# A change to a kernel

A Trainium2 kernel in Tile. Each change is traced through the code before it is run; then its result is given, and at the end why.

## The inputs

From the reference program:

~~~python
D_MODEL = 1024
BATCH = 1
SEQ = 2048
DEPTH = 2
DEC_BATCH = 1
DEC_SEQ = 32
PAST_LEN = 512
CHUNK = 64
HEAD_DIM = 64
ATTN_SCALE = HEAD_DIM ** -0.5
POOL_WINDOWS = (2, 4, 8, 16)
N_POOL_GROUPS = 4
C_POOL = D_MODEL // 2
POOL_GROUP = C_POOL // N_POOL_GROUPS
POOL_PAD = 15
SWA_HEADS = (D_MODEL // 2) // HEAD_DIM
SWA_KV_HEADS = 2
SWA_REP = SWA_HEADS // SWA_KV_HEADS
WINDOW = 128
SWA_NB = WINDOW // CHUNK
MIX_AB = C_POOL + SWA_HEADS * HEAD_DIM
AB_IN = MIX_AB + 2 * SWA_KV_HEADS * HEAD_DIM + MIX_AB
FOX_HEADS = D_MODEL // HEAD_DIM
MIX_C = FOX_HEADS * HEAD_DIM
C_IN = 4 * MIX_C + FOX_HEADS
QBLK = 128
FORGET_BIAS_INIT = 3.0
NORM_EPS = 1e-6
NEG_INF = -1e30
F32 = jnp.float32
kernel_name = 'chunk_causal_pool_swa_fox_hybrid_step'
_drawn_inputs = setup_inputs
def setup_inputs(seed: int = 0) -> dict:
    key = jax.random.key(seed)
    ks = jax.random.split(key, 24)
    nrm = lambda i, shape: jax.random.normal(ks[i], shape, F32)
    return {
        'x_prompt': nrm(0, (BATCH, SEQ, D_MODEL)),
        'x_sample': nrm(1, (DEC_BATCH, DEC_SEQ, D_MODEL)),
        'state_pool': nrm(2, (DEC_BATCH, POOL_PAD, C_POOL)),
        'cache_swa_k': nrm(3, (DEC_BATCH, WINDOW, SWA_KV_HEADS, HEAD_DIM)),
        'cache_swa_v': nrm(4, (DEC_BATCH, WINDOW, SWA_KV_HEADS, HEAD_DIM)),
        'cache_fox_k': nrm(5, (DEC_BATCH, PAST_LEN, FOX_HEADS, HEAD_DIM)),
        'cache_fox_v': nrm(6, (DEC_BATCH, PAST_LEN, FOX_HEADS, HEAD_DIM)),
        'cache_fox_logf': jax.nn.log_sigmoid(FORGET_BIAS_INIT + nrm(7, (DEC_BATCH, PAST_LEN, FOX_HEADS))),
        'norm0_g': 1.0 + 0.02 * nrm(8, (D_MODEL,)),
        'w_in0': nrm(9, (D_MODEL, AB_IN)) * D_MODEL ** -0.5,
        'w_pool': nrm(10, (N_POOL_GROUPS, POOL_GROUP, POOL_GROUP)) * POOL_GROUP ** -0.5,
        'pool_scale': 1.0 + 0.1 * nrm(11, (C_POOL,)),
        'swa_qn_g': 1.0 + 0.02 * nrm(12, (HEAD_DIM,)),
        'swa_kn_g': 1.0 + 0.02 * nrm(13, (HEAD_DIM,)),
        'swa_sinks': 0.5 * nrm(14, (SWA_HEADS,)),
        'w_out0': nrm(15, (MIX_AB, D_MODEL)) * MIX_AB ** -0.5,
        'norm1_g': 1.0 + 0.02 * nrm(16, (D_MODEL,)),
        'w_in1': nrm(17, (D_MODEL, C_IN)) * D_MODEL ** -0.5,
        'b_forget': FORGET_BIAS_INIT + 0.5 * nrm(18, (FOX_HEADS,)),
        'fox_qn_g': 1.0 + 0.02 * nrm(19, (HEAD_DIM,)),
        'fox_kn_g': 1.0 + 0.02 * nrm(20, (HEAD_DIM,)),
        'w_out1': nrm(21, (MIX_C, D_MODEL)) * MIX_C ** -0.5,
    }
def setup_inputs(seed=0):
    import zlib
    import numpy as np
    out = dict(_drawn_inputs(seed))
    spreads = {}
    factors = {'cache_fox_logf': 12.244,
     'norm0_g': 2.927,
     'swa_qn_g': 8.0,
     'swa_kn_g': 2.806,
     'swa_sinks': 64.0,
     'norm1_g': 2.798,
     'fox_qn_g': 8.0,
     'fox_kn_g': 2.944}
    for name, (base, spread) in spreads.items():
        noise = np.random.default_rng([zlib.crc32(name.encode()), seed]).standard_normal(out[name].shape)
        drawn = base * np.exp(spread * noise) if base else spread * noise
        out[name] = __import__('jax').numpy.asarray(drawn.astype(out[name].dtype))
    for name, factor in factors.items():
        out[name] = (out[name] * factor).astype(out[name].dtype)
    return out
~~~

## The kernel

This version passes the check below. Parts that the changes do not touch are left out, as marked.

~~~python
from contextlib import ExitStack
import concourse.bass as bass
import concourse.tile as tile
from concourse import mybir
from concourse.masks import make_identity
from concourse._compat import with_exitstack
F32 = mybir.dt.float32
F32R = mybir.dt.float32r
BF16 = mybir.dt.bfloat16
AF = mybir.ActivationFunctionType
ALU = mybir.AluOpType
AX = mybir.AxisListType
PSUM = bass.MemoryType.PSUM
P = 128
D = 1024
KT = D // P
NTOK = 2048
NS = 32
NALL = NTOK + NS
NT = NTOK // P
# ... lines 21 to 23 left out
HD = 64
PAST = 512
WIN = 128
# ... lines 27 to 31 left out
CW = 256
def f32(ap):
    return ap.bitcast(F32)
@with_exitstack
def hybrid_step_kernel(ctx: ExitStack, tc: tile.TileContext, *args):
    nc = tc.nc
    (x_prompt, x_sample, state_pool, cache_swa_k, cache_swa_v, cache_fox_k, cache_fox_v, cache_fox_logf,
     norm0_g, w_in0, w_pool, pool_scale, swa_qn_g, swa_kn_g, swa_sinks, w_out0,
     norm1_g, w_in1, b_forget, fox_qn_g, fox_kn_g, w_out1,
     yp, ys, pool_p, pool_s, swk_p, swv_p, swk_s, swv_s, fk_p, fv_p, fl_p, fk_s, fv_s, fl_s) = args
    xp = x_prompt.rearrange("o t d -> (o t) d")
    xs = x_sample.rearrange("o t d -> (o t) d")
    ypo = yp.rearrange("o t d -> (o t) d")
    yso = ys.rearrange("o t d -> (o t) d")
    fkp = fk_p.rearrange("o t h d -> (o t) (h d)")
    fvp = fv_p.rearrange("o t h d -> (o t) (h d)")
    fks = fk_s.rearrange("o t h d -> (o t) (h d)")
    fvs = fv_s.rearrange("o t h d -> (o t) (h d)")
    def pool_of(**kw):
# ... lines 51 to 59 stand in the diff
    h1T = dram([D, NALL], "h1T")
    q1 = dram([NS, D], "q1")
    k1 = dram([NS, D], "k1")
    v1 = dram([NS, D], "v1")
    qT = dram([16, 2, HD, NTOK], "qT")
    kT = dram([16, 2, HD, NTOK], "kT")
    vH = dram([NTOK, 16, 2 * HD], "vH")
    sg1T = dram([D, NALL], "sg1T")
    m1T = dram([D, NALL], "m1T")
    cT = dram([256, P], "cT")
    cS = dram([80, P], "cS")
    const = ctx.enter_context(pool_of(name="const", bufs=1))
    small = ctx.enter_context(pool_of(name="small", bufs=4))
# ... lines 73 to 78 left out
    ident = ctile([P, P], "ident")
    make_identity(nc, ident)
    identb = ctile([P, P], "identb", BF16)
    nc.vector.tensor_copy(identb, ident)
    maskb = ctile([P, P], "maskb", BF16)
    with pool_of(name="setup", bufs=1) as setup:
# ... lines 85 to 89 left out
    gqs = load_bcast(swa_qn_g, HD, "gqs")
    gks = load_bcast(swa_kn_g, HD, "gks")
    gqf = load_bcast(fox_qn_g, HD, "gqf")
    gkf = load_bcast(fox_kn_g, HD, "gkf")
    for t in (gqs, gqf):
        nc.vector.tensor_scalar_mul(t, t, -(HD ** -0.5))
# ... lines 96 to 100 left out
    fpre = ctile([P, NT, 16], "fpre")
    fpre_s = ctile([NS, 16], "fpre_s")
    mhs = ctile([P, KT, 2 * NS], "mhs", F32R)
    def rstd_of(ss, np_, n, count):
        v = small.tile([P, n], F32, name="rv", tag=f"rv{n}")[:np_]
        r = small.tile([P, n], F32, name="rr", tag=f"rr{n}")[:np_]
        t = small.tile([P, n], F32, name="rt", tag=f"rt{n}")[:np_]
# ... lines 108 to 114 left out
    def split(hi, lo, src, eng_hi, eng_lo):
        if eng_hi is nc.scalar:
            nc.scalar.copy(hi, src)
        else:
            eng_hi.tensor_copy(hi, src)
        eng_lo.tensor_tensor(out=lo, in0=src, in1=f32(hi), op=ALU.subtract)
    pending = []
    def store(dst, src, eng=None):
        pending.append((dst, src, eng or nc.sync))
    def flush(n=0):
        while len(pending) > n:
            dst, src, eng = pending.pop(0)
            eng.dma_start(dst, src)
    class Proj:
        def __init__(self, es, w, tagp, cw, side):
# ... lines 130 to 135 stand in the diff
            self.hs = self.hp.tile([P, KT, 2 * NS], F32R, name="hs", tag="hs")
        def at(self, which, tok, n):
            for (c0, w), t in zip(PIECES, self.h):
                if c0 <= tok and tok + n <= c0 + w:
                    return t[:, which, :, tok - c0:tok - c0 + n]
        def norm(self, xprompt, xsample, g):
            with pool_of(name="norm", bufs=1) as npool:
                gB = npool.tile([P, D], F32, name="gB", tag="gB")
                nc.sync.dma_start(gB, g.unsqueeze(0).to_broadcast([P, D]))
                for t in range(NT + 1):
                    n = P if t < NT else NS
                    xt = npool.tile([P, D], F32, name="xt", tag="xt", bufs=3)[:n]
                    nc.sync.dma_start(xt, xprompt[t * P:(t + 1) * P, :] if t < NT else xsample)
                    pst = self.pt.tile([P, KT, P], F32, name="hps", tag="hps")
                    ss = small.tile([P, 1], F32, name="ss", tag="ss")[:n]
                    nc.scalar.activation(self.at(1, t * P, n) if n == P else pst[:n], xt.rearrange(
                        "p (k t) -> p k t", k=KT), AF.Square, accum_out=ss)
# ... lines 153 to 160 left out
                    for kt in range(KT):
                        nc.tensor.transpose(ps[:, kt, :], hn[:, kt * P:(kt + 1) * P], ident[:n, :n])
                    hi = self.at(0, t * P, n)
                    lo = self.at(1, t * P, n)
                    nc.scalar.copy(hi, ps)
                    nc.vector.tensor_tensor(out=lo, in0=ps, in1=f32(hi), op=ALU.subtract)
                    if t == NT:
                        nc.scalar.copy(self.hs[:, :, 0:NS], f32(hi))
                        nc.scalar.copy(self.hs[:, :, NS:2 * NS], f32(lo))
        def load(self, srcT):
            with pool_of(name="hload", bufs=3) as lp:
                for c0, n in [(c0, P) for c0 in range(0, NTOK, P)] + [(NTOK, NS)]:
                    st = lp.tile([P, KT, P], F32, name="hst", tag="hst")[:, :, :n]
# ... lines 174 to 176 left out
                    split(hi, lo, st, nc.scalar, nc.vector)
                    if c0 == NTOK:
                        nc.scalar.copy(self.hs[:, :, 0:NS], f32(hi))
                        nc.scalar.copy(self.hs[:, :, NS:2 * NS], f32(lo))
        def weights(self, cols, fast=False):
            width = sum(n for _, n in cols)
            hi = self.wp.tile([P, KT, self.cw], F32R, name="whi", tag="whi")[:, :, :width]
            lo = self.wp.tile([P, KT, self.cw], F32R, name="wlo", tag="wlo")[:, :, :width]
            for k in range(KT):
                st = self.wp.tile([P, self.cw], F32, name="wst", tag="wst", bufs=3)[:, :width]
# ... lines 187 to 190 left out
                if fast:
                    split(hi[:, k], lo[:, k], st, nc.scalar, nc.vector)
                else:
                    split(hi[:, k], lo[:, k], st, nc.gpsimd, nc.gpsimd)
            return hi, lo
        def prefetch(self, plan, fast=False):
            self.plan = [list(c) for c in plan]
            self.ahead = self.weights(self.plan.pop(0), fast)
        def next_weights(self):
            cur = self.ahead
            self.ahead = self.weights(self.plan.pop(0)) if self.plan else None
            return cur
        def token_major(self, cols, evac, evac_s):
            whi, wlo = self.next_weights()
            width = sum(n for _, n in cols)
            per = 2 if 2 * width <= 512 else 1
            for t0 in range(0, NT, per):
                ps = self.pm.tile([P, 512], F32, name="pm", tag="pm")[:, :per * width].rearrange(
                    "p (t c) -> p t c", t=per)
                for j in range(per):
                    hi, lo = (self.at(k, (t0 + j) * P, P) for k in range(2))
                    i = 0
                    for kt in range(KT):
                        for a, b in ((hi, whi), (hi, wlo), (lo, whi)):
                            nc.tensor.matmul(ps[:, j, :], a[:, kt, :], b[:, kt, :], start=(i == 0),
                                             stop=(i == 3 * KT - 1))
                            i += 1
                had = len(pending)
                evac(ps, t0, per)
                flush(len(pending) - had)
            ps = self.pm.tile([P, 512], F32, name="pm", tag="pm")[:2 * NS, :width]
            i = 0
            for kt in range(KT):
# ... lines 224 to 230 stand in the diff
            flush()
        def col_chunk(self, whi, wlo, c, tch):
            c0, n = PIECES[tch]
            hi, lo = (self.at(k, c0, n) for k in range(2))
            ps = self.pm.tile([P, 512], F32, name="pm", tag="pm")[:, :n]
            i = 0
            for kt in range(KT):
                for a, b in ((whi, hi), (whi, lo), (wlo, hi)):
# ... lines 239 to 256 stand in the diff
        pj.pm = es.enter_context(pool_of(name="apm", bufs=4, space=PSUM))
        ev_es = ExitStack()
        pj.ev = ev_es.enter_context(pool_of(name="ae", bufs=2))
        wpl_hi = pj.hp.tile([P, 4, P], F32R, name="wpl_hi", tag="wpl_hi")
        wpl_lo = pj.hp.tile([P, 4, P], F32R, name="wpl_lo", tag="wpl_lo")
        spT = pj.hp.tile([P, 4, PAD], F32, name="spT", tag="spT")
        invc = pj.hp.tile([P, PAD], F32, name="invc", tag="invc")
        pj.prefetch([[(1024, 256)]] + [[(512 + c * CW, CW)] for c in range(2)]
# ... lines 265 to 288 stand in the diff
        for j in range(PAD):
            nc.gpsimd.memset(invc[:, j:j + 1], 1.0 / (j + 1))
        with pool_of(name="plw", bufs=1) as plw:
            wst = plw.tile([P, 4, P], F32, name="wst4", tag="wst4")
            nc.sync.dma_start(wst, w_pool.rearrange("g c d -> c g d"))
            split(wpl_hi, wpl_lo, wst, nc.gpsimd, nc.gpsimd)
            sp = plw.tile([PAD, 512], F32, name="sp", tag="sp")
            nc.sync.dma_start(sp, state_pool.rearrange("o t c -> (o t) c"))
            spp = pj.pt.tile([P, KT, P], F32, name="hps", tag="hps")
            for g in range(4):
                nc.tensor.transpose(spp[:, g, :PAD], sp[:, g * P:(g + 1) * P], ident[:PAD, :PAD])
            nc.vector.tensor_copy(spT, spp[:, 0:4, :PAD])
        nc.sync.dma_start(swk_s.rearrange("o t h d -> (o t) (h d)")[0:WIN - NS, :],
# ... lines 302 to 324 stand in the diff
                    flush()
                    store(sg0T[r0:r0 + P, c0:c0 + n], sg)
        for g, win in enumerate(WINDOWS):
            whi, wlo = pj.next_weights()
            prev = None
            for tch in range(NTC):
                last = tch == NTC - 1
                c0, nall = PIECES[tch]
                psu = pj.col_chunk(whi, wlo, 0, tch)
# ... lines 334 to 337 left out
                else:
                    nc.vector.tensor_copy(ext[:, 0:PAD], prev[:, PIECES[tch - 1][1]:][:, :PAD])
                nc.scalar.copy(ext[:, PAD:PAD + npr], psu[:, :npr])
                psg = pj.col_chunk(whi, wlo, P, tch)
# ... lines 342 to 346 left out
                if last:
                    exs = pe.tile([P, PAD + NS], F32, name="exs", tag="exs", bufs=1)
                    nc.vector.tensor_copy(exs[:, 0:PAD], spT[:, g, :])
                    nc.scalar.copy(exs[:, PAD:], psu[:, npr:])
                    segs.append((exs, NS, npr))
                for e, n, at in segs:
# ... lines 353 to 364 left out
                    if tch == 0:
# ... lines 366 to 370 left out
                    split(dh[:, at:at + n], dl[:, at:at + n], df, nc.vector, nc.vector)
                    if last:
                        tp = pj.pm.tile([P, 512], F32, name="pm", tag="pm")
                        nc.tensor.transpose(tp[:PAD, 0:P], e[:, n:PAD + n], ident)
# ... lines 375 to 378 left out
                psw = pj.pm.tile([P, 512], F32, name="pm", tag="pm")[:, :nall]
# ... lines 380 to 384 left out
                flush()
                store(m0T[g * P:(g + 1) * P, c0:c0 + nall], mx, nc.scalar if g == 3 else nc.sync)
                prev = ext
        flush()
    def load_out_weights(pool, wl, w):
        hi = pool.tile([P, KT, D], F32R, name="wohi", tag="wohi", bufs=1)
        lo = pool.tile([P, KT, D], F32R, name="wolo", tag="wolo", bufs=1)
        for kt in range(KT):
            st = wl.tile([P, D], F32, name="xr", tag="xr")
            nc.sync.dma_start(st, w[kt * P:(kt + 1) * P, :])
            split(hi[:, kt], lo[:, kt], st, nc.scalar, nc.vector)
        return hi, lo
    def out_proj(pp, pool, lhs, whi, wlo, xres, dst, n, eng):
        for half in range(2):
            cs = slice(half * 512, (half + 1) * 512)
            ps = pp.tile([P, 512], F32, name="po", tag="po")
            i = 0
            if n == P:
                hi, lo = lhs
                for kt in range(KT):
                    for a, b in ((hi, whi), (hi, wlo), (lo, whi)):
                        nc.tensor.matmul(ps, a[:, kt, :], b[:, kt, cs], start=(i == 0), stop=(i == 3 * KT - 1))
                        i += 1
            else:
                for kt in range(KT):
                    for b in (whi, wlo):
                        nc.tensor.matmul(ps[:2 * NS], lhs[:, kt, :], b[:, kt, cs], start=(i == 0),
                                         stop=(i == 2 * KT - 1))
                        i += 1
                t = pool.tile([NS, 512], F32, name="pos", tag="pos", bufs=1)
                nc.scalar.copy(t, ps[NS:2 * NS, :])
# ... lines 416 to 418 left out
    with ExitStack() as es:
        wk = es.enter_context(pool_of(name="b1", bufs=2))
        wm = es.enter_context(pool_of(name="b2", bufs=2))
        bp = es.enter_context(pool_of(name="b3", bufs=1))
        wl = es.enter_context(pool_of(name="b4", bufs=2))
        p_t = es.enter_context(pool_of(name="bpt", bufs=2, space=PSUM))
        p_s = es.enter_context(pool_of(name="bps", bufs=2, space=PSUM))
        p_a = es.enter_context(pool_of(name="bpa", bufs=2, space=PSUM))
        p_o = es.enter_context(pool_of(name="bpo", bufs=2, space=PSUM))
        rel = wk.tile([P, 2 * P], F32, name="rel", tag="rel", bufs=1)
        nc.gpsimd.iota(rel, pattern=[[-1, 2 * P]], base=P, channel_multiplier=1,
                       allow_small_or_imprecise_dtypes=True)
        nc.vector.scalar_tensor_tensor(out=rel, in0=rel, scalar=-1.0, in1=rel, op0=ALU.mult, op1=ALU.max)
        bias = wk.tile([P, 8, 2 * P], F32, name="bias", tag="bias", bufs=1)
        for h in range(8):
# ... lines 434 to 440 stand in the diff
        def prep_k(ksrc, vsrc, n, kdst, vdst):
            kf = wk.tile([P, P], F32, name="kf", tag="kf")[:n]
            nc.sync.dma_start(kf, ksrc)
            kh = wk.tile([P, 2, 3 * HD], F32R, name="kh", tag="kh")[:n]
            kf3 = kf.rearrange("p (h d) -> p h d", d=HD)
            split(kh[:, :, 0:HD], kh[:, :, HD:P], kf3, nc.gpsimd, nc.gpsimd)
            nc.gpsimd.tensor_copy(kh[:, :, P:], kf3)
            pt = p_t.tile([P, 4, P], F32, name="pt", tag="pt")[:, :, :n]
            for kv in range(2):
                for a in range(2):
                    nc.tensor.transpose(pt[:, 2 * kv + a, :],
                                        f32(kh[:, kv, a * HD:a * HD + P]), ident[:n, :n])
            nc.scalar.copy(kdst, pt)
            vf = wk.tile([P, 2, HD], F32, name="vf", tag="vf")[:n]
            nc.sync.dma_start(vf, vsrc.rearrange("t (h d) -> t h d", d=HD))
            split(vdst[:, :, 0:HD], vdst[:, :, HD:P], vf, nc.gpsimd, nc.gpsimd)
        class Tile:
            pass
        def stage_load(t):
            o = Tile()
            o.t = t
# ... lines 462 to 490 stand in the diff
            for g in range(2):
                pt = p_t.tile([P, 4, P], F32, name="pt", tag="pt")[:, :, :nq]
                for j in range(4):
                    nc.tensor.transpose(pt[:, j, :], f32(qh[:, 4 * g + j, :]), ident[:nq, :nq])
                nc.scalar.copy(o.qs[:, 4 * g:4 * g + 4, :], pt)
            return o
        def stage_scores(o):
            nq, nk = o.nq, o.nk
            pr = wk.tile([P, 8, 256], F32, name="pr", tag="pr")[:nq, :, :nk]
            mn = small.tile([P, 8], F32, name="mn", tag="mn")[:nq]
            sm = small.tile([P, 8], F32, name="sm", tag="sm")[:nq]
            es_ = small.tile([P, 8], F32, name="es_", tag="es_")[:nq]
            for h2 in range(4):
                ps = p_s.tile([P, 2, 256], F32, name="ps", tag="ps")[:nq, :, :nk]
                for j in range(2):
                    h = 2 * h2 + j
                    kv = h // 4
                    nc.tensor.matmul(ps[:, j, :], o.qs[:, h, :], o.keys[2 * kv], start=True, stop=False)
                    nc.tensor.matmul(ps[:, j, :], o.qs[:, h, :], o.keys[2 * kv + 1], start=False, stop=True)
                    nc.vector.tensor_tensor_reduce(out=pr[:, h, :], in0=ps[:, j, :], in1=o.bt[:nq, h, :], scale=1.0,
                                                   scalar=nsink[:nq, h:h + 1], op0=ALU.add, op1=ALU.min,
                                                   accum_out=mn[:, h:h + 1])
                    nc.scalar.activation(pr[:, h, :], pr[:, h, :], AF.Exp, bias=mn[:, h:h + 1], scale=-1.0,
                                         accum_out=sm[:, h:h + 1])
            nc.vector.tensor_tensor(out=es_, in0=mn, in1=nsink[:nq], op=ALU.subtract)
# ... lines 516 to 521 left out
        def stage_values(o):
            nq, r0 = o.nq, o.r0
            sg = wm.tile([P, 4, P], F32, name="sg", tag="sg")[:, :, :nq]
            nc.sync.dma_start(sg, sg0T[:, r0:r0 + nq].rearrange("(k p) t -> p k t", p=P))
            mp = wm.tile([P, 4, P], F32, name="mp", tag="mp", bufs=1)[:, :, :nq]
            nc.sync.dma_start(mp, m0T[:, r0:r0 + nq].rearrange("(k p) t -> p k t", p=P))
            mh = wl.tile([P, KT, P], F32R, name="mh", tag="mh")
            ml = wl.tile([P, KT, P], F32R, name="ml", tag="ml")
            if nq == P:
# ... lines 531 to 535 left out
            split(hi[:, 0:4], lo[:, 0:4], mp, nc.gpsimd, nc.gpsimd)
            mix = wm.tile([P, 4, P], F32, name="mix", tag="mix")[:, :, :nq]
            for g in range(2):
                pa = p_a.tile([P, 4, P], F32, name="pa", tag="pa")[:, :, :nq]
                off = 0
                for bi, (nb, vv) in enumerate(o.blocks):
                    pt = p_t.tile([P, 4, P], F32, name="pt", tag="pt")[:nb, :, :nq]
                    for j in range(4):
                        nc.tensor.transpose(pt[:, j, :], o.pr[:, 4 * g + j, off:off + nb], ident[:nq, :nq])
                    ph = wm.tile([P, 4, P], F32R, name="ph", tag="ph")[:nb, :, :nq]
                    pl = wm.tile([P, 4, P], F32R, name="pl", tag="pl")[:nb, :, :nq]
                    split(ph, pl, pt, nc.scalar, nc.vector)
                    nc.tensor.matmul(pa, vv[:, g, :], ph, start=(bi == 0), stop=False)
                    nc.tensor.matmul(pa, vv[:, g, :], pl, start=False, stop=(bi == len(o.blocks) - 1))
# ... lines 550 to 552 left out
                nc.scalar.copy(tmp[0:64], pe[64:128, 0])
                nc.scalar.copy(tmp[64:128], pe[0:64, 1])
# ... lines 555 to 563 left out
        def stage_norm(o):
# ... lines 565 to 571 left out
            for g in range(2):
                pt = p_t.tile([P, 4, P], F32, name="pt", tag="pt")[:, :, :n]
# ... lines 574 to 598 left out
    with ExitStack() as es:
        pj = Proj(es, w_in1, "c", CW + 16, "right")
        p_t = es.enter_context(pool_of(name="ept", bufs=1, space=PSUM))
        p_a = es.enter_context(pool_of(name="epa", bufs=1, space=PSUM))
        pj.pm = es.enter_context(pool_of(name="cpm", bufs=4, space=PSUM))
        p_s = es.enter_context(pool_of(name="eps", bufs=1, space=PSUM))
        ev_es = ExitStack()
        pj.ev = ev_es.enter_context(pool_of(name="ce", bufs=2))
# ... lines 607 to 609 left out
        for qc in range(4):
            c0 = qc * CW
            cols = [(2048 + c0, CW)] + ([(4096, 16)] if qc == 3 else [])
            def ev_v(ps, t0, per):
                vt = pj.ev.tile([P, 2, CW], F32, name="vt", tag="vt")[:, :per]
                nc.scalar.copy(vt, ps[:, :, 0:CW])
                store(rows(fvp[:, c0:c0 + CW], t0, per), vt)
                vh = pj.ev.tile([P, 2, 4, 2 * HD], F32R, name="vh", tag="vh")[:, :per]
# ... lines 618 to 621 left out
                if qc == 3:
                    nc.vector.tensor_tensor(out=fpre[:, t0:t0 + per, :], in0=ps[:, :, CW:CW + 16],
                                            in1=bfb.unsqueeze(1).to_broadcast([P, per, 16]), op=ALU.add)
            def ev_v_s(so):
                nc.sync.dma_start(v1[:, c0:c0 + CW], so[:, 0:CW])
                nc.sync.dma_start(fvs[:, c0:c0 + CW], so[:, 0:CW])
                if qc == 3:
                    nc.vector.tensor_tensor(out=fpre_s, in0=so[:, CW:CW + 16], in1=bfb[:NS], op=ALU.add)
            pj.token_major(cols, ev_v, ev_v_s)
        with pool_of(name="lf", bufs=1) as lf:
# ... lines 632 to 652 left out
            lp = log_sigmoid(fpre, [P, NT, 16])
# ... lines 654 to 656 left out
            def running_sums(src_h, nt, dst, tag):
# ... lines 658 to 670 left out
                for j in range(0, n, P):
                    m = min(P, n - j)
                    ptr = p_t.tile([P, 512], F32, name="pt", tag="pt")[:m, :P]
                    nc.tensor.transpose(ptr, fo[:, j:j + m], ident)
# ... lines 675 to 677 left out
            lph = lf.tile([P, 16, NT], F32, name="lph", tag="lph")
            nc.vector.tensor_copy(lph, lp.rearrange("p t h -> p h t"))
            running_sums(lph, NT, cT, "p")
            lc = lf.tile([P, 4, 16], F32, name="lc", tag="lc")
            nc.sync.dma_start(lc, cache_fox_logf.rearrange("o (t p) h -> p (o t) h", p=P))
            lsh = lf.tile([P, 16, 5], F32, name="lsh", tag="lsh")
            nc.vector.memset(lsh, 0.0)
            nc.vector.tensor_copy(lsh[:, :, 0:4], lc.rearrange("p t h -> p h t"))
            nc.vector.tensor_copy(lsh[:NS, :, 4:5], ls.unsqueeze(2))
            running_sums(lsh, 5, cS, "s")
        ev_es.close()
# ... lines 689 to 727 stand in the diff
        eye2 = wk.tile([NS, 2 * NS], BF16, name="eye2", tag="eye2")
        for hh in range(2):
            nc.vector.tensor_copy(eye2[:, hh * NS:(hh + 1) * NS], identb[:NS, :NS])
        def cached(t, old, new, cols):
            nc.sync.dma_start(t[:, 0:4, :], old.rearrange("o (t p) h d -> p (o t) (h d)", p=P)[:, :, cols])
            nc.sync.dma_start(t[:NS, 4, :], new[:, cols])
        def sample_pair(hp):
            hc = slice(hp * P, (hp + 1) * P)
            kp = wk.tile([P, 5, P], F32, name="ckp", tag="ckp")
            cached(kp, cache_fox_k, k1, hc)
            qp = wk.tile([NS, P], F32, name="qps", tag="qps")
            nc.sync.dma_start(qp, q1[:, hc])
            cb = wk.tile([2 * NS, NK], F32, name="cbs", tag="cbs")
            for hh in range(2):
                nc.sync.dma_start(cb[hh * NS:(hh + 1) * NS], cSh[2 * hp + hh:2 * hp + hh + 1, 0:NK].to_broadcast([NS, NK]))
            vp = wk.tile([P, 5, P], F32, name="cvp", tag="cvp")
# ... lines 744 to 747 left out
            pt = p_s.tile([P, 1024], F32, name="pss", tag="pss")
            for j in range(4):
                nc.tensor.transpose(pt[:, j * P:(j + 1) * P], kp[:, j, :], ident)
            nc.tensor.transpose(pt[:, PAST:NK], kp[:NS, 4, :], ident[:NS, :NS])
            nc.tensor.transpose(pt[:, NK:NK + NS], qp, ident[:NS, :NS])
            qhi = wk.tile([P, 2, NS], F32R, name="qhi", tag="qhi")
            qlo = wk.tile([P, 2, NS], F32R, name="qlo", tag="qlo")
            for hh in range(2):
                r = slice(hh * HD, (hh + 1) * HD)
                for t in (qhi, qlo):
                    nc.gpsimd.memset(f32(t[r, 1 - hh]), 0.0)
                split(qhi[r, hh], qlo[r, hh], pt[r, NK:NK + NS], nc.vector, nc.vector)
            khi = wk.tile([P, NK], F32R, name="khi", tag="khi")
            klo = wk.tile([P, NK], F32R, name="klo", tag="klo")
            split(khi, klo, pt[:, 0:NK], nc.scalar, nc.vector)
# ... lines 763 to 771 left out
            pr = wk.tile([2 * NS, 5 * P], F32, name="prs", tag="prs")
# ... lines 773 to 775 left out
            nc.scalar.activation(pr[:, :NK], pr[:, :NK], AF.Exp, bias=mn[:, 0:1], scale=-1.0, accum_out=rs)
            nc.vector.reciprocal(rs, rs)
            vhi = wk.tile([P, 5, P], F32R, name="vhi", tag="vhi")
            vlo = wk.tile([P, 5, P], F32R, name="vlo", tag="vlo")
            split(vhi, vlo, vp, nc.gpsimd, nc.gpsimd)
            yield
            pt = p_t.tile([P, 512], F32, name="pt", tag="pt")[:, :10 * NS].rearrange("p (b q) -> p b q", b=5)
            for b in range(5):
                nc.tensor.transpose(pt[:, b, :], pr[:, b * P:(b + 1) * P], ident[:2 * NS, :2 * NS])
            ph = wk.tile([P, 5, 2 * NS], F32R, name="phs", tag="phs")
            pl = wk.tile([P, 5, 2 * NS], F32R, name="pls", tag="pls")
            split(ph, pl, pt, nc.scalar, nc.vector)
# ... lines 788 to 792 left out
            op = wk.tile([2 * NS, P], F32, name="ops", tag="ops")
            nc.vector.tensor_scalar_mul(op, pa, rs[:, 0:1])
            yield
            pt = p_t.tile([P, 512], F32, name="pt", tag="pt")
            nc.tensor.transpose(pt[:, 0:2 * NS], op, ident[:2 * NS, :2 * NS])
            for hh in range(2):
                r = slice(hh * HD, (hh + 1) * HD)
                nc.vector.tensor_scalar_mul(oT[r, hp, :], pt[r, hh * NS:(hh + 1) * NS], 0.5)
        sgs = []
# ... lines 802 to 812 stand in the diff
                    nc.vector.scalar_tensor_tensor(out=sg, in0=sg, scalar=1.0, in1=ps, op0=ALU.add, op1=ALU.mult)
                    flush()
                    store(sg1T[r0:r0 + P, c0:c0 + n], sg, nc.scalar if gc == 3 else nc.sync)
                    if tch == NTC - 1:
                        t = pe.tile([P, NS], F32, name="sgs", tag="sgs", bufs=8)
                        nc.vector.tensor_copy(t, sg[:, n - NS:])
                        sgs.append(t)
                    if unit % 4 == 0 and unit < 32:
                        flight.append(sample_pair(unit // 4))
                    flight = [g for g in flight if next(g, 0) is None]
                    unit += 1
        flush()
        while flight:
            flight = [g for g in flight if next(g, 0) is None]
        for hp in range(8):
            nc.vector.tensor_tensor(out=sgs[hp], in0=oT[:, hp, :], in1=sgs[hp], op=ALU.mult)
            split(mhs[:, hp, 0:NS], mhs[:, hp, NS:2 * NS], sgs[hp], nc.vector, nc.vector)
    with ExitStack() as es:
        st = es.enter_context(pool_of(name="d1", bufs=1))
        ws = es.enter_context(pool_of(name="d2", bufs=2))
        wk = es.enter_context(pool_of(name="d3", bufs=2))
        p_t = es.enter_context(pool_of(name="dpt", bufs=3, space=PSUM))
        p_a = es.enter_context(pool_of(name="dpa", bufs=1, space=PSUM))
        p_s = es.enter_context(pool_of(name="dps", bufs=2, space=PSUM))
        HALF = NTOK // 2
        def load_head(h, half):
            qs, ka, kb, vhl, cb = [wk.tile([P, HALF], F32 if n == "cb" else F32R, name=n, tag=f"{n}{half}",
                                           bufs=2 - half) for n in ("qs", "ka", "kb", "vhl", "cb")]
            ts = slice(half * HALF, (half + 1) * HALF)
            vhl = vhl.rearrange("p (t c) -> p t c", c=P)
            nc.gpsimd.dma_start(qs, qT[h, :, :, ts].rearrange("w d t -> (w d) t"))
            nc.gpsimd.dma_start(ka, kT[h, :, :, ts].rearrange("w d t -> (w d) t"))
            for w in range(2):
                nc.gpsimd.dma_start(kb[w * HD:(w + 1) * HD, :], kT[h, 1 - w, :, ts])
            nc.sync.dma_start(cb, cTh[h:h + 1, ts].to_broadcast([P, HALF]))
            nc.gpsimd.dma_start(vhl, vH[ts, h, :].rearrange("(t p) c -> p t c", p=P))
            tiles[h, half] = qs, ka, kb, vhl, cb
# ... lines 850 to 852 left out
        def scores(h, qb, sm, prs):
# ... lines 854 to 856 left out
            pr = st.tile([P, NTOK], F32, name="pr", tag="pr", bufs=8)
            prs.append(pr)
            mns = []
            for c0 in range(0, L, SCH):
                n = min(SCH, L - c0)
                _, ka, kb, _, cb = tiles[h, c0 // HALF]
                ps = p_s.tile([P, SCH], F32, name="ps", tag="ps")
                for s0 in range(0, n, 512):
                    m = min(512, n - s0)
                    diag = c0 + s0 + m == L
                    ks = slice(s0, s0 + m)
# ... lines 868 to 875 left out
                mns.append(mn)
# ... lines 877 to 879 left out
        def values(h, I, prs, dst, a, o):
# ... lines 881 to 888 left out
            for b in range(nkb):
                r0 = max(0, b - 4 * I)
                pt = p_t.tile([P, 4, P], F32, name="pt", tag="pt")
# ... lines 892 to 911 left out
        def finish(hp, I, op, rs):
            cs = slice(I * 512, (I + 1) * 512)
            pt = p_t.tile([P, 4, P], F32, name="pt", tag="pt")
# ... lines 915 to 943 left out
        def score_group(h, I):
            hp = h // 2
            if hp not in rsd:
                rsd[hp] = small.tile([P, 2, NT], F32, name="rs", tag="rs", bufs=3)
# ... lines 948 to 969 left out
        for n, (h, I) in enumerate(seq):
            hp, hh = divmod(h, 2)
# ... lines 972 to 977 left out
            if hh == 0:
                opd[hp, I] = ws.tile([P, 512], F32, name="op", tag="op", bufs=6)
# ... lines 980 to 990 left out
            ps = p_s.tile([P, SCH], F32, name="ps", tag="ps")
# ... lines 992 to 1009 left out
        for t0 in range(0, NT, 2):
            mix = st.tile([P, KT, 2 * P], F32, name="pr", tag="pr", bufs=8)
            nc.sync.dma_start(mix, m1T[:, t0 * P:(t0 + 2) * P].rearrange("(k p) t -> p k t", p=P))
            for j in range(2):
                r0 = (t0 + j) * P
# ... lines 1015 to 1025 left out
def kernel(**inputs):
# ... lines 1027 to 1033 left out
    for name in _INS:
        a = _np.ascontiguousarray(inputs[name])
        arrays[f"in_{name}_dram"] = a
        args.append(nc.dram_tensor(f"in_{name}_dram", a.shape, _mybir.dt.from_np(a.dtype), kind="ExternalInput").ap())
    for i, (shape, dtype) in enumerate(_OUTS):
        dt = _mybir.dt.from_np(_np.dtype(dtype))
        args.append(nc.dram_tensor(f"out_{i}_dram", shape, dt, kind="ExternalOutput").ap())
# ... lines 1041 to 1044 left out
~~~

## The check

Each version is built for the chip and then run in the instruction-level simulator with its race detector on. The run must end, and the outputs must be finite and agree with the reference within bounds. A version can fail by a data race, a semaphore race, a deadlock, NaN or inf, wrong values, a read of memory that it has not written, or a refusal by the build. The simulator fills memory that was never written with NaN and refuses most reads of bytes that still belong to an earlier tile. Tile gives a tile its slot at its first write; tiles of one tag take their slots in the order in which the code first writes them, while other ready work may be reordered; a deadlock over slots is found when the kernel is built.

## Change 1, to the kernel above

~~~diff
--- before.py
+++ after.py
@@ -51,9 +51,12 @@
         return tc.tile_pool(reuse_waits="tile", **kw)
     def dram(shape, name):
         return tc.dram_tile(shape, F32, name=name)
-    q0 = dram([NALL, 512], "q0")
-    k0 = dram([NALL, 128], "k0")
-    v0 = dram([NALL, 128], "v0")
+    q0 = dram([NS, 512], "q0")
+    k0 = dram([NS, 128], "k0")
+    v0 = dram([NS, 128], "v0")
+    qT0 = dram([8, 2, HD, NTOK], "qT0")
+    kT0 = dram([2, 2, HD, NTOK], "kT0")
+    vH0 = dram([NTOK, 2, 2 * HD], "vH0")
     m0T = dram([512, NALL], "m0T")
     sg0T = dram([512, NALL], "sg0T")
     x1 = dram([NALL, D], "x1")
@@ -130,6 +133,9 @@
             self.w = w
             self.cw = cw
             self.ev = None
+            self.nh = 8
+            self.hb = 3
+            self.late = []
             self.hp = es.enter_context(pool_of(name=tagp + "h", bufs=1, side=side))
             self.wp = es.enter_context(pool_of(name=tagp + "w", bufs=2))
             self.h = [self.hp.tile([P, 2, KT, n], F32R, name=f"h{i}", tag=f"h{i}") for i, (_, n) in enumerate(PIECES)]
@@ -224,7 +230,7 @@
                 for b in (whi, wlo):
                     nc.tensor.matmul(ps, self.hs[:, kt, :], b[:, kt, :], start=(i == 0), stop=(i == 2 * KT - 1))
                     i += 1
-            so = self.ev.tile([NS, self.cw], F32, name="so", tag="so", bufs=1)[:, :width]
+            so = self.ev.tile([P, self.cw], F32, name="so", tag="so", bufs=1)[:NS, :width]
             nc.scalar.copy(so, ps[NS:2 * NS, :])
             nc.vector.tensor_tensor(out=so, in0=ps[0:NS, :], in1=so, op=ALU.add)
             evac_s(so)
@@ -239,18 +245,33 @@
                     nc.tensor.matmul(ps, a[:, kt, c:c + P], b[:, kt, :], start=(i == 0), stop=(i == 3 * KT - 1))
                     i += 1
             return ps
+        def turns(self, new=None):
+            for f in self.late:
+                f()
+            self.late = [new] if new else []
         def head_norm(self, src, np_, nh, gB, eng):
-            sq = self.ev.tile([P, 8, HD], F32, name="sq", tag="sq", bufs=1)[:np_, :nh]
+            sq = self.ev.tile([P, self.nh, HD], F32, name="sq", tag="sq", bufs=1)[:np_, :nh]
             nc.scalar.activation(sq, src, AF.Square)
             ss = small.tile([P, 8], F32, name="ssh", tag="ssh")[:np_, :nh]
             nc.vector.tensor_reduce(out=ss, in_=sq, axis=AX.X, op=ALU.add)
             r = rstd_of(ss, np_, nh, HD)
-            o = self.ev.tile([P, 8, HD], F32, name="hno", tag="hno", bufs=3)[:np_, :nh]
+            o = self.ev.tile([P, self.nh, HD], F32, name="hno", tag="hno", bufs=self.hb)[:np_, :nh]
             nc.vector.tensor_tensor(out=o, in0=src, in1=r.unsqueeze(2).to_broadcast([np_, nh, HD]), op=ALU.mult)
             eng.tensor_tensor(out=o, in0=o, in1=gB[:np_].unsqueeze(1).to_broadcast([np_, nh, HD]), op=ALU.mult)
             return o
     def rows(ap, t0, per):
         return ap[t0 * P:(t0 + per) * P, :].rearrange("(t p) c -> p t c", p=P)
+    def turn(pt, ev, o, t0, h0, npair, dstT):
+        pt = pt[:, :npair * 2 * P].rearrange("p (h t) -> p h t", h=npair)
+        for hp in range(npair):
+            for t in range(2):
+                nc.tensor.transpose(pt[:, hp, t * P:(t + 1) * P], o[:, t, hp * P:(hp + 1) * P], ident)
+        hl = ev.tile([P, 2, npair, 2 * P], F32R, name="qhl", tag="qhl", bufs=npair)
+        split(hl[:, 0], hl[:, 1], pt, nc.scalar, nc.vector)
+        for hh in range(2):
+            for w in range(2):
+                store(dstT[h0 + hh:h0 + 2 * npair:2, w, :, t0 * P:(t0 + 2) * P].rearrange("h d t -> d h t"),
+                      f32(hl[hh * HD:(hh + 1) * HD, w]))
     with ExitStack() as es:
         pj = Proj(es, w_in0, "a", CW, "left")
         pj.pt = es.enter_context(pool_of(name="apt", bufs=2, space=PSUM))
@@ -265,24 +286,31 @@
                     + [[(1792 + c * CW, CW)] for c in range(2)]
                     + [[(g * P, P), (1280 + g * P, P)] for g in range(4)], fast=True)
         pj.norm(xp, xs, norm0_g)
+        pj.nh = 4
+        def turn0(o, t0, h0, npair, dstT, ev):
+            pt = (pj.pm.tile([P, 512], F32, name="pm", tag="pm") if npair == 1 else
+                  pj.pt.tile([P, KT, P], F32, name="hps", tag="hps").rearrange("p k t -> p (k t)")[:, 0:512])
+            turn(pt, ev, o, t0, h0, npair, dstT)
         def ev_kv_full(ps, t0, per):
-            vt = pj.ev.tile([P, 2, P], F32, name="vt", tag="vt")
-            nc.scalar.copy(vt, ps[:, :, 128:256])
-            store(rows(v0, t0, per), vt)
-            if t0 + per == NT:
-                nc.sync.dma_start(swv_p.rearrange("o t h d -> (o t) (h d)"), vt[:, 1, :])
+            vh = pj.ev.tile([P, 2, 2, P], F32R, name="vh", tag="vh")
+            split(vh[:, :, :, 0:HD], vh[:, :, :, HD:], ps[:, :, 128:256].rearrange("p t (h d) -> p t h d", d=HD),
+                  nc.scalar, nc.vector)
+            store(rows(vH0.rearrange("t h c -> t (h c)"), t0, per), f32(vh).rearrange("p t h c -> p t (h c)"))
             kt_ = pj.ev.tile([P, 2, P], F32, name="kt_", tag="kt_", bufs=1)
             nc.vector.tensor_copy(kt_, ps[:, :, 0:128])
             o = pj.head_norm(kt_.rearrange("p t (h d) -> p (t h) d", d=HD), P, 4, gks, nc.gpsimd)
             oo = o.rearrange("p (t h) d -> p t (h d)", t=2)
-            store(rows(k0, t0, per), oo)
             if t0 + per == NT:
+                vt = pj.ev.tile([P, pj.cw], F32, name="so", tag="so", bufs=1)[:, :P]
+                nc.scalar.copy(vt, ps[:, 1, 128:256])
+                nc.sync.dma_start(swv_p.rearrange("o t h d -> (o t) (h d)"), vt)
                 nc.sync.dma_start(swk_p.rearrange("o t h d -> (o t) (h d)"), oo[:, 1, :])
+            pj.turns(lambda ev=pj.ev: turn0(oo, t0, 0, 1, kT0, ev))
         def ev_kv_s(so):
             o = pj.head_norm(so[:, 0:128].rearrange("p (h d) -> p h d", d=HD), NS, 2, gks, nc.gpsimd)
             oo = o.rearrange("p h d -> p (h d)")
-            nc.sync.dma_start(k0[NTOK:NALL, :], oo)
-            nc.sync.dma_start(v0[NTOK:NALL, :], so[:, 128:256])
+            nc.sync.dma_start(k0, oo)
+            nc.sync.dma_start(v0, so[:, 128:256])
             nc.sync.dma_start(swk_s.rearrange("o t h d -> (o t) (h d)")[WIN - NS:WIN, :], oo)
             nc.sync.dma_start(swv_s.rearrange("o t h d -> (o t) (h d)")[WIN - NS:WIN, :], so[:, 128:256])
         pj.token_major([(1024, 256)], ev_kv_full, ev_kv_s)
@@ -302,23 +330,32 @@
                           cache_swa_k.rearrange("o t h d -> (o t) (h d)")[NS:WIN, :])
         nc.sync.dma_start(swv_s.rearrange("o t h d -> (o t) (h d)")[0:WIN - NS, :],
                           cache_swa_v.rearrange("o t h d -> (o t) (h d)")[NS:WIN, :])
+        pj.ev = ev_es.enter_context(pool_of(name="aq", bufs=2))
+        pj.hb = 2
+        pj.nh = 8
         for qc in range(2):
             c0 = qc * CW
             def ev_q(ps, t0, per, c0=c0):
                 o = pj.head_norm(ps.rearrange("p t (h d) -> p (t h) d", d=HD), P, 8, gqs, nc.gpsimd)
-                store(rows(q0[:, c0:c0 + CW], t0, per), o.rearrange("p (t h) d -> p t (h d)", t=per))
+                oo = o.rearrange("p (t h) d -> p t (h d)", t=per)
+                pj.turns(lambda: turn0(oo, t0, c0 // HD, 2, qT0, pj.ev))
             def ev_q_s(so, c0=c0):
                 o = pj.head_norm(so.rearrange("p (h d) -> p h d", d=HD), NS, 4, gqs, nc.gpsimd)
-                nc.sync.dma_start(q0[NTOK:NALL, c0:c0 + CW], o.rearrange("p h d -> p (h d)"))
+                nc.sync.dma_start(q0[:, c0:c0 + CW], o.rearrange("p h d -> p (h d)"))
             pj.token_major([(512 + c0, CW)], ev_q, ev_q_s)
+        whi, wlo = pj.next_weights()
+        first = pj.col_chunk(whi, wlo, 0, 0)
+        pj.turns()
+        flush()
+        ev_es.close()
         pe = es.enter_context(pool_of(name="ape", bufs=2, side="right"))
-        ev_es.close()
         for gc in range(2):
-            whi, wlo = pj.next_weights()
+            if gc:
+                whi, wlo = pj.next_weights()
             for cc in range(2):
                 r0 = gc * CW + cc * P
                 for tch in range(NTC):
-                    ps = pj.col_chunk(whi, wlo, cc * P, tch)
+                    ps = first if gc + cc + tch == 0 else pj.col_chunk(whi, wlo, cc * P, tch)
                     c0, n = PIECES[tch]
                     sg = pe.tile([P, TCH], F32, name="sg", tag="sg")[:, :n]
                     nc.scalar.activation(sg, ps, AF.Silu)
@@ -434,7 +471,6 @@
             nc.vector.tensor_scalar_mul(bias[:, h, :], rel, 2.0 ** (-(h + 1)))
         nc.vector.memset(bias[0:64, :, 192:256], BIG)
         nc.vector.memset(bias[64:128, :, 0:64], BIG)
-        kk = {}
         v2 = {}
         kabs = wm.tile([P, 4, WIN + NS], F32R, name="kabs", tag="kabs", bufs=1)
         v2s = wm.tile([P, 2, 2, P], F32R, name="v2s", tag="v2s", bufs=1)
@@ -462,29 +498,31 @@
             o.nq = nq = P if t < NT else NS
             o.r0 = r0 = t * P
             if t < NT:
-                for u in (t, t + 1):
-                    if u not in kk and u < NT:
-                        kk[u] = wk.tile([P, 4, 2 * P], F32R, name="kk", tag="kk", bufs=4)
-                v2[t] = wk.tile([P, 2, P], F32R, name="v2", tag="v2", bufs=5)
-                prep_k(k0[r0:r0 + P, :], v0[r0:r0 + P, :], P, kk[t][:, :, P:], v2[t])
-                if t + 1 < NT:
-                    nc.gpsimd.tensor_copy(kk[t + 1][:, :, 0:P], f32(kk[t][:, :, P:]))
                 b0 = 0 if t > 0 else 128
                 o.nk = 256 - b0
-                o.keys = [kk[t][:, i, b0:] for i in range(4)]
+                ts = slice(r0 + b0 - 128, r0 + 128)
+                kk = wk.tile([P, 2, 2, 2 * P], F32R, name="kk", tag="kk", bufs=3)[:, :, :, :o.nk]
+                nc.gpsimd.dma_start(kk[:, 0], kT0[:, :, :, ts].rearrange("h w d t -> (w d) h t"))
+                for w in range(2):
+                    nc.gpsimd.dma_start(kk[w * HD:(w + 1) * HD, 1], kT0[:, 1 - w, :, ts].rearrange("h d t -> d h t"))
+                v2[t] = wk.tile([P, 2, P], F32R, name="v2", tag="v2", bufs=5)
+                nc.gpsimd.dma_start(v2[t], vH0[r0:r0 + P, :, :])
+                o.qs = wk.tile([P, 8, P], F32R, name="qs", tag="qs", bufs=3)
+                nc.gpsimd.dma_start(o.qs, qT0[:, :, :, r0:r0 + P].rearrange("h w d t -> (w d) h t"))
+                o.keys = [kk[:, a, kv, :] for kv in range(2) for a in range(2)]
                 o.blocks = [(P, v2[t - 1])] if t > 0 else []
                 o.blocks.append((P, v2[t]))
                 o.bt = bias[:, :, b0:256]
-            else:
-                prep_k(cache_swa_k.rearrange("o t h d -> (o t) (h d)"), cache_swa_v.rearrange(
-                    "o t h d -> (o t) (h d)"), P, kabs[:, :, 0:P], v2s[:, 0])
-                prep_k(k0[r0:r0 + NS, :], v0[r0:r0 + NS, :], NS, kabs[:, :, P:], v2s[:NS, 1])
-                o.nk = WIN + NS
-                o.keys = [kabs[:, i, :] for i in range(4)]
-                o.blocks = [(P, v2s[:, 0]), (NS, v2s[:NS, 1])]
-                o.bt = bias[:NS, :, 0:WIN + NS]
+                return o
+            prep_k(cache_swa_k.rearrange("o t h d -> (o t) (h d)"), cache_swa_v.rearrange(
+                "o t h d -> (o t) (h d)"), P, kabs[:, :, 0:P], v2s[:, 0])
+            prep_k(k0, v0, NS, kabs[:, :, P:], v2s[:NS, 1])
+            o.nk = WIN + NS
+            o.keys = [kabs[:, i, :] for i in range(4)]
+            o.blocks = [(P, v2s[:, 0]), (NS, v2s[:NS, 1])]
+            o.bt = bias[:NS, :, 0:WIN + NS]
             qf = wk.tile([P, 8, HD], F32, name="qf", tag="qf")[:nq]
-            nc.sync.dma_start(qf, q0[r0:r0 + nq, :].rearrange("t (h d) -> t h d", d=HD))
+            nc.sync.dma_start(qf, q0.rearrange("t (h d) -> t h d", d=HD))
             qh = wk.tile([P, 8, P], F32R, name="qh", tag="qh", bufs=1)[:nq]
             split(qh[:, :, 0:HD], qh[:, :, HD:P], qf, nc.gpsimd, nc.gpsimd)
             o.qs = wk.tile([P, 8, P], F32R, name="qs", tag="qs", bufs=3)[:, :, :nq]
@@ -689,39 +727,30 @@
         pj.ev = ev_es.enter_context(pool_of(name="cq", bufs=2))
         cTh = cT.rearrange("(h t) k -> h (t k)", h=16)
         cSh = cS.rearrange("(h t) k -> h (t k)", h=16)
-        def turn(o, t0, c0, dstT):
-            pt = p_t.tile([P, 512], F32, name="pt", tag="pt").rearrange("p (h t) -> p h t", h=2)
-            for hp in range(2):
-                for t in range(2):
-                    nc.tensor.transpose(pt[:, hp, t * P:(t + 1) * P], o[:, t, hp * P:(hp + 1) * P], ident)
-            hl = pj.ev.tile([P, 2, 2, 2 * P], F32R, name="qhl", tag="qhl")
-            split(hl[:, 0], hl[:, 1], pt, nc.scalar, nc.vector)
-            for hh in range(2):
-                for w in range(2):
-                    store(dstT[c0 // HD + hh:c0 // HD + 4:2, w, :, t0 * P:(t0 + 2) * P].rearrange("h d t -> d h t"),
-                          f32(hl[hh * HD:(hh + 1) * HD, w]))
         for base, gB, dst, dstT, out_p, out_s in ((0, gqf, q1, qT, None, None), (1024, gkf, k1, kT, fkp, fks)):
             for qc in range(4):
                 c0 = qc * CW
-                late = []
+                def turn1(oo, t0, c0=c0, dstT=dstT):
+                    turn(p_t.tile([P, 512], F32, name="pt", tag="pt"), pj.ev, oo, t0, c0 // HD, 2, dstT)
                 def ev_q(ps, t0, per):
                     o = pj.head_norm(ps.rearrange("p t (h d) -> p (t h) d", d=HD), P, 8, gB, nc.gpsimd)
                     oo = o.rearrange("p (t h) d -> p t (h d)", t=per)
                     if out_p is not None:
                         store(rows(out_p[:, c0:c0 + CW], t0, per), oo)
-                    if late:
-                        turn(*late.pop())
-                    late.append((oo, t0, c0, dstT))
+                    pj.turns(lambda: turn1(oo, t0))
                 def ev_q_s(so):
-                    turn(*late.pop())
                     o = pj.head_norm(so.rearrange("p (h d) -> p h d", d=HD), NS, 4, gB, nc.gpsimd)
                     oo = o.rearrange("p h d -> p (h d)")
                     nc.sync.dma_start(dst[:, c0:c0 + CW], oo)
                     if out_s is not None:
                         nc.sync.dma_start(out_s[:, c0:c0 + CW], oo)
                 pj.token_major([(base + c0, CW)], ev_q, ev_q_s)
+        whi, wlo = pj.next_weights()
+        first = pj.col_chunk(whi, wlo, 0, 0)
+        pj.turns()
+        flush()
+        ev_es.close()
         pe = es.enter_context(pool_of(name="cpe", bufs=2, side="right"))
-        ev_es.close()
         NK = PAST + NS
         wk = es.enter_context(pool_of(name="e2", bufs=1))
         oT = wk.tile([P, 8, NS], F32, name="oT", tag="oT")
@@ -802,11 +831,12 @@
         flight = []
         unit = 0
         for gc in range(4):
-            whi, wlo = pj.next_weights()
+            if gc:
+                whi, wlo = pj.next_weights()
             for tch in range(NTC):
                 for cc in range(2):
                     r0 = gc * CW + cc * P
-                    ps = pj.col_chunk(whi, wlo, cc * P, tch)
+                    ps = first if unit == 0 else pj.col_chunk(whi, wlo, cc * P, tch)
                     c0, n = PIECES[tch]
                     sg = pe.tile([P, TCH], F32, name="sg", tag="sg", bufs=3)[:, :n]
                     nc.scalar.activation(sg, ps, AF.Tanh, scale=0.5)
~~~

### Trace

1. The diff in order.
 - DRAM tiles: q0, k0, v0 shrink to the 32 sample rows. qT0, kT0, vH0 are new.
 - Proj gains nh, hb and late. Tag "so" becomes [P, cw], cut to NS rows.
 - `turns` defers callbacks, and `head_norm` sizes come from nh and hb.
 - `turn` becomes shared, with tag "qhl" at bufs=npair.
 - Phase A: kv evacuation uses vh, "so" and `turn0`. A second pool "aq" opens, and the first gate chunk is computed before ev_es closes.
 - Phase B: kk, v2 and qs are loaded by gpsimd DMA, and prep_k is kept for the sample only.
 - Phase C: local `turn` and `late` are replaced by `turn1` and `pj.turns`. ev_q_s no longer turns, and a flush and close come after the first gate chunk.

2. Space in phase A. Old "ae": vt 2048, kt_ 1024, so 1024, sq 2048, hno 6144, total 12288. New "ae": vh 4096, kt_ 1024, so 1024, sq 1024, hno 3072, qhl 2048, total 12288. "aq" adds so 1024, sq 2048, hno 4096, qhl 8192, total 15360. Pool "norm" sat on top of "ae" with at least gB 4096 and xt 12288, 16384 bytes, and was closed before "aq" opens. The peak does not rise. PSUM: hps is 2 banks times 2, pm is 4 banks, total 8, as before.

3. Kv evacuation. ps is [P, 2, 256]. vh[:, :, :, 0:HD] takes the high part and vh[:, :, :, HD:] the low part. ScalarE reads PSUM and writes SBUF, and VectorE has one PSUM input. Both are legal. The store fills vH0 rows t0*128 onward for t0 = 0, 2, ..., 14. vt from tag "so" is written at t0=14 and read by its own DMA; the sample `so` follows in that slot. Closed.

4. Is "qhl" with one slot in "ae" a slot deadlock? At unit t0=4 the turn of unit 2 writes qhl while the stores of unit 0's qhl are still in `pending`; `flush(len(pending) - had)` emits them after evac. Those DMAs read only the earlier qhl and wait on nothing from the later one. They sit on the SP queue while the blocked copy sits on ScalarE, so they can go ahead and release the slot. No cycle.

5. Is hno with two slots in "aq" a cycle? At the end of qc=0 the holders are the t0=14 tile and the sample tile. The next tile can take the sample's slot once its q0 DMA is done. The t0=14 tile's transposes do not depend on the new tile either. No cycle.

6. Which arguments does a callback carried over a boundary use in phase A? The kv callback left at t0=14 runs in the first ev_q. Its oo and t0 are locals of that ev_kv_full call, kT0 and heads are fixed, and `ev=pj.ev` was bound at creation, so it keeps "ae", which is still open. For ev_q, c0 is a default parameter of ev_q, hence local to the call. The t0=14 callback of qc=0 therefore turns into heads 0 to 3 even when run in qc=1. The last one runs in `pj.turns()` before `ev_es.close()`. All of qT0 and kT0 is written: kT0[hh:2:2] names one head, qT0[h0+hh:h0+4:2] names two.

7. Phase B loads. At t=0, b0=128 and ts = 0:128; at t=1, ts = 0:256; at t=15, ts = 1792:2048. "(w d) h t" puts high on partitions 0 to 63 and low on 64 to 127, the layout in which qs pairs with kk[:, 0]; kk[:, 1] has the halves swapped. keys come as kv-major, index 2*kv+a, as stage_scores reads them. gpsimd moves F32 DRAM to F32R tiles, the queue that may cast. v2 gets vH0[r0:r0+128], shape [128, 2, 128]. Each tile's `blocks` names at most two, and in trace order at most four are held at once, with five slots.

8. Same question for phase C. Each qc executes `def turn1(oo, t0, c0=c0, dstT=dstT)`, and ev_q runs `pj.turns(lambda: turn1(oo, t0))`. oo and t0 are locals of the ev_q call, but turn1 is not: it is a name of the enclosing kernel function, looked up when the lambda is called. The defaults protect c0 only inside the function object bound at that moment.

9. By hand for base 0. qc=0, t0=0: late is empty, lambda(0) is queued. t0=2: lambda(0) runs with turn1 of c0=0, correct. t0=8: lambda(6) runs, correct. t0=14: lambda(12) runs and lambda(14) is queued. The new ev_q_s no longer turns, while the old one ran `turn(*late.pop())` with c0 and dstT stored in the tuple. Loop goes to qc=1: turn1 is rebound with c0=256. First ev_q of qc=1, t0=0: `pj.turns` runs lambda(14) of qc=0, which now calls turn1 with c0=256. It stores to qT heads 4 to 7, tokens 1792 to 2047.

10. Does anything else write qT[0:4, :, :, 1792:2048]? qc=1's own t0=14 callback runs in qc=2 and goes to heads 8 to 11; qc=2's goes to heads 12 to 15. qc=3's runs after the k pass begins, with dstT=kT and c0=0, so it puts q data into kT heads 0 to 3. K's qc=0 to 2 land four heads too high, and k's qc=3 is right, since the final `pj.turns()` sees the last turn1. Nothing writes qT heads 0 to 3 for tokens 1792 to 2047.

11. Is that region read? `load_head(h, half)` with half=1 takes ts = 1024:2048 and `nc.gpsimd.dma_start(qs, qT[h, :, :, ts]...)`. For h=0 it copies the 256 unwritten columns into qs. Those columns are the queries of blocks 14 and 15; the scoring lines are left out, but qs is the attention query operand, so unwritten NaN fill enters the score matmuls and through Exp the outputs.

12. Remaining places. `first` in phase C holds one pm slot of four through turns, which use p_t; the condition unit == 0 coincides with gc=0, tch=0, cc=0. In phase A `first` holds one of four pm slots while turns use pj.pt. Both close.

13. Forecast. The late-bound turn1 is fixed at trace time and certain on every schedule. It misplaces the last token pair of seven of eight column groups and leaves four qT heads unwritten there. The unwritten bytes carry NaN fill, so a NaN is expected to be met before any value comparison; reporting it as a read of unwritten memory is the near alternative.

Verdict before the run: it produces NaN or inf (chance of passing: 3 in 100).

### Result

The version produced NaN or inf.

~~~text
NonfiniteError: qT_70 has 32768 nan elements, 25%
~~~

## Trying a fix

Steps 8 to 11 found this fault. `qT_70` is `qT`; half=1 for one head reads 2*64*1024 = 131072 elements, and 256 unwritten tokens make 2*64*256 = 32768 of them NaN, the message's 25%. Each callback must keep the `turn1` current when queued.

~~~diff
--- before.py
+++ after.py
@@ -738,5 +738,5 @@
                     if out_p is not None:
                         store(rows(out_p[:, c0:c0 + CW], t0, per), oo)
-                    pj.turns(lambda: turn1(oo, t0))
+                    pj.turns(lambda f=turn1: f(oo, t0))
                 def ev_q_s(so):
                     o = pj.head_norm(so.rearrange("p (h d) -> p h d", d=HD), NS, 4, gB, nc.gpsimd)
~~~

The default f is bound inside ev_q, so each t0=14 callback keeps its own c0 and dstT. All 16 heads of qT and kT are then written for tokens 1792 to 2047. Tiles, slots and trace order stay as they were: hno keeps three slots and qhl two in "cq". The remaining risk is wrong values or a race in the new layout, which the NaN could have hidden. Chance of passing: 90 in 100.

The patched version passed the check.

The pass confirms that the late lookup of `turn1` was the fault and that no second one lay behind it in the simulator; the patched version was not run on a chip. The patch cures the fault and gives up nothing: every turn still runs one unit late, and `pj.turns` stays shared. The printed phase A callbacks need no such mending, since `turn0` is not rebound and `pj.ev` is not rebound while an `ev_q` callback waits.

## Why change 1 failed

The rule comes from Python code: a lambda looks up an enclosing function's name when it is called. Before the change, `late.append((oo, t0, c0, dstT))` stored the values, and `turn(*late.pop())` in `ev_q_s` emptied the list within the same trip.

By the code, a chip would be harmed too (not run): it would read whatever the DRAM held in the unwritten part, and the last 256 tokens of `qT` heads 4 to 15 and `kT` heads 0 to 11 would hold misplaced q or k data.

The trace in hindsight. Steps 8 to 10 hold and decided it: they ask which scope binds `turn1` and follow the last callback into the next trip. The result shows the NaN reported on qT itself, so step 11's path through the left-out scoring lines and Exp was not needed, and it settles step 13's doubt between NaN and unwritten memory. The slot and layout closures of steps 4, 5 and 7 are supported by the patched version's pass, in the simulator only.

To carry over. When a change defers work through a closure past the end of a loop trip, list every free name in the closure, find which scope rebinds it, and check which value it has for the last callback carried into the next trip.
